# A change to a kernel

A Trainium2 kernel in raw Bass for eight cores. Each change is traced through the code before it is run; then its result is given, and at the end why.

## The inputs

From the reference program:

~~~python
D_MODEL = 1024
BATCH = 8
SEQ = 2048
DEPTH = 4
DEC_BATCH = 128
DEC_SEQ = 4
PAST_LEN = 16384
D_MIX = D_MODEL
D_POOL = D_MIX // 4
POOL_WINDOWS = (2, 4, 8, 16)
POOL_GROUPS = len(POOL_WINDOWS)
POOL_GC = D_POOL // POOL_GROUPS
POOL_PAST = max(POOL_WINDOWS) - 1
D_SCONV = (D_MIX - D_POOL) // 2
D_CCONV = D_MIX - D_POOL - D_SCONV
SCONV_K = 3
CCONV_K = 31
FFN_K = 3
D_FF = ((8 * D_MODEL // 3 + 127) // 128) * 128
D_IN = D_POOL + 3 * D_SCONV + 2 * D_CCONV
EPS = 1e-6
def setup_inputs(seed: int = 0) -> dict:
    key = jax.random.key(seed)
    ks = iter(jax.random.split(key, 32))
    def nrm(shape, s):
        return jax.random.normal(next(ks), shape, jnp.float32) * s
    return {
        "x_prompt": nrm((BATCH, SEQ, D_MODEL), 1.0),
        "x_sample": nrm((DEC_BATCH, DEC_SEQ, D_MODEL), 1.0),
        "c_prompt": nrm((BATCH, D_MODEL), 1.0),
        "c_sample": nrm((DEC_BATCH, D_MODEL), 1.0),
        "state_pool": nrm((DEPTH, DEC_BATCH, POOL_PAST, D_POOL), 1.0),
        "state_sconv": nrm((DEPTH, DEC_BATCH, SCONV_K - 1, D_SCONV), 1.0),
        "state_cconv": nrm((DEPTH, DEC_BATCH, CCONV_K - 1, D_CCONV), 0.5),
        "state_ffn": nrm((DEPTH, DEC_BATCH, FFN_K - 1, 2 * D_FF), 1.0),
        "w_ada": nrm((DEPTH, D_MODEL, 6 * D_MODEL), 0.5 * D_MODEL ** -0.5),
        "b_ada": nrm((DEPTH, 6 * D_MODEL), 0.01),
        "g_mix_pre": 1.0 + nrm((DEPTH, D_MODEL), 0.05),
        "g_mix_post": 1.0 + nrm((DEPTH, D_MODEL), 0.05),
        "g_ffn_pre": 1.0 + nrm((DEPTH, D_MODEL), 0.05),
        "g_ffn_post": 1.0 + nrm((DEPTH, D_MODEL), 0.05),
        "w_in": nrm((DEPTH, D_MODEL, D_IN), D_MODEL ** -0.5),
        "pool_w": nrm((DEPTH, POOL_GROUPS, POOL_GC, POOL_GC), POOL_GC ** -0.5),
        "pool_scale": 1.0 + nrm((DEPTH, D_POOL), 0.1),
        "sconv_w": nrm((DEPTH, SCONV_K, D_SCONV), SCONV_K ** -0.5),
        "cconv_w": nrm((DEPTH, CCONV_K, D_CCONV), CCONV_K ** -0.5),
        "cconv_b": nrm((DEPTH, D_CCONV), 0.01),
        "cln_g": 1.0 + nrm((DEPTH, D_CCONV), 0.05),
        "cln_b": nrm((DEPTH, D_CCONV), 0.01),
        "w_out": nrm((DEPTH, D_MIX, D_MODEL), D_MIX ** -0.5),
        "w_up": nrm((DEPTH, D_MODEL, 2 * D_FF), D_MODEL ** -0.5),
        "ffn_conv_w": nrm((DEPTH, FFN_K, 2 * D_FF), FFN_K ** -0.5),
        "w_down": nrm((DEPTH, D_FF, D_MODEL), D_FF ** -0.5),
    }
~~~

## The kernel

This version passes the check below. Parts that the changes do not touch are left out, as marked.

~~~python
import numpy as np
import concourse.bass as bass
import concourse.mybir as mybir
from concourse.bass_utils import run_bass_kernel_spmd
F32 = mybir.dt.float32
BF16 = mybir.dt.bfloat16
AF = mybir.ActivationFunctionType
ALU = mybir.AluOpType
NCORES = 8
D = 1024
KC = 8
DEPTH = 4
SEQ = 2048
NS = 64
DP, DS, DC, DFF = 256, 384, 384, 2816
DIN = 2176
NFC = 44
NPAIR = 22
EPS = 1e-6
NPC = 512
NPIECE = SEQ // NPC
NCOL = NPC + NS
HP, HS, HC, HF = 15, 2, 30, 2
RPW = NPC + 28
OT_P, OT_S = 0, 2 * (HP + NS)
OT_C = OT_S + 3 * (HS + 32)
OT_F = OT_C + 3 * (HC + NS)
NOT = OT_F + NFC * (HF + 32)
PO = {}
_o = 0
for _n, _r in (("b_ada", 48), ("g_mix_pre", 8), ("g_mix_post", 8), ("g_ffn_pre", 8), ("g_ffn_post", 8),
               ("pool_scale", 2), ("sconv_w", 9), ("cconv_w", 96), ("cconv_b", 3), ("cln_g", 3),
               ("cln_b", 3), ("ffn_conv_w", 132)):
    PO[_n] = _o
    _o += _r
NPT = _o
# ... lines 37 to 43 stand in the diff
    return NPC if seg == "p" else NS
class Done:
    def __init__(self, nc, name, known, step=1):
        self.sem, self.name, self.step, self.known = nc.alloc_semaphore(name), name, step, known
        self.value, self.made = 0, {}
    def inc(self, key):
        self.value += self.step
        self.made[key] = self.value
        return self.sem
    def at(self, key):
        if self.known is None:
            return self.made.get(key, self.step)
        return self.known[self.name][key]
class Queue:
    def __init__(self, engine):
        self.engine, self.past = engine, {}
    def wait_ge(self, done, key):
        v = done.at(key)
        if self.past.get(done.name, 0) < v:
            self.engine.wait_ge(done.sem, v)
            self.past[done.name] = v
class Banks:
    def __init__(self, banks):
        self.banks, self.groups, self.of = banks, [], {}
    def take(self, g):
        n = len(self.groups)
        self.of[g] = self.banks[n % len(self.banks)]
        self.groups.append(g)
        return self.of[g], (self.groups[n - len(self.banks)] if n >= len(self.banks) else None)
def program(nc, known):
    def din(name, shape):
        return nc.dram_tensor(name, list(shape), F32, kind="ExternalInput").ap()
    def dout(name, shape):
        return nc.dram_tensor(name, list(shape), F32, kind="ExternalOutput").ap()
    xp_d = din("xp", [NPIECE, 128, KC * NPC])
    xs_d = din("xs", [128, KC * NS])
    cc_d = din("cc", [128, KC * 17])
    stp_d = din("st_pool", [DEPTH, 128, 2 * 16 * HP])
    sts_d = din("st_sconv", [DEPTH, 128, 3 * 16 * HS])
    stc_d = din("st_cconv", [DEPTH, 128, 3 * 16 * (HC + 4)])
    stf_d = din("st_ffn", [DEPTH, 128, NFC * 16 * HF])
    wada_d = din("w_ada", [DEPTH, 16, 128, KC * 384])
    pt_d = din("ptab", [128, DEPTH * NPT])
    win_d = {name: din(f"w_in_{name}", [DEPTH, 128, KC * n]) for name, c0, n in WIN_PARTS}
    pw_d = din("pool_w", [2, 64, DEPTH * 2 * 64])
# ... lines 89 to 94 stand in the diff
    oop_d = dout("o_old_pool", [DEPTH, 128, 2 * 16 * HP])
    ooc_d = dout("o_old_cconv", [DEPTH, 128, 3 * 16 * (HC + 4)])
    nwords = 53100
    arena = nc.alloc_sbuf_tensor("arena", [128, nwords], F32)
    psum = nc.alloc_psum_tensor("psum", [128, 4096], F32)
    top = [0]
    def alloc(words):
        lo = top[0]
        top[0] += words
        assert top[0] <= nwords, top[0]
        return lo
# ... lines 106 to 108 left out
    def new(words, dt=F32):
        return at(alloc(words), words, dt)
# ... lines 111 to 119 left out
    CAT = chunks(hc_lo + KC * NCOL // 2, KC, BF16)
# ... lines 121 to 137 left out
    HALO_S = [new(3 * HS).rearrange("p (c n) -> p c n", c=3) for _ in range(DEPTH)]
    HALO_C = [new(3 * HC // 2, BF16).rearrange("p (c n) -> p c n", c=3) for _ in range(DEPTH)]
    HALO_F = [new(NFC * HF // 2, BF16).rearrange("p (c r) -> p c r", c=NFC) for _ in range(DEPTH)]
    MODT = new(48 * 17).rearrange("p (c s) -> p c s", c=48)
    UPSP = new(2 * 16 * HP).rearrange("p (c b r) -> p c b r", c=2, r=HP)
    ZSP = new(3 * 16 * HS).rearrange("p (c b r) -> p c b r", c=3, r=HS)
    UPS = new(NFC * 16 * HF // 2, BF16).rearrange("p (c b r) -> p c b r", c=NFC, b=16)
    OT = new(NOT)
    TAIL_P = OT[:, OT_P:OT_S].rearrange("p (c n) -> p c n", c=2)
    TAIL_S = OT[:, OT_S:OT_C].rearrange("p (c n) -> p c n", c=3)
    GT = OT[:, OT_C:OT_F].rearrange("p (c n) -> p c n", c=3)
    FST = OT[:, OT_F:NOT].rearrange("p (c n) -> p c n", c=NFC)
    def padded(lo, hist, dt):
# ... lines 151 to 164 stand in the diff
    GATE = [at(vq_lo + i * NCOL, NCOL) for i in range(2)]
    CA = at(vq_lo + 2 * NCOL, NCOL)
    LNM, LNR = new(512), new(512)
    CW = new(96 * 16, BF16).rearrange("p (k n) -> p k n", k=96)
    RP = [new(4 * RPW // 2, BF16).rearrange("p (g n) -> p g n", g=4) for _ in range(3)]
    RPS = [at(hc_lo + i * 2 * 16 * (HC + 4), 2 * 16 * (HC + 4), BF16).rearrange("p (g n) -> p g n", g=4) for i in range(2)]
    m_hi = top[0]
    top[0] = m_lo
    UPB = [padded(alloc((HF + NPC + 16 * (HF + 4)) // 2), HF, BF16) for _ in range(NUPB)]
    ACC = [new(NCOL) for _ in range(NACC)]
    top[0] = max(top[0], m_hi)
    bank = [psum[:, i * 512:(i + 1) * 512] for i in range(8)]
    ring = Banks([bank[i] for i in (0, 1, 2, 3, 4, 6)])
    STAT = {"p": bank[5], "s": bank[7][:, 0:NS]}
    def pcol(l, name, idx):
        o = PO[name] + idx
        return PT[:, l, o:o + 1]
# ... lines 182 to 185 left out
    def by4(ap):
        return ap.rearrange("p (b j) -> p b j", j=4)
    pe_done, act_done, dve_done = Done(nc, "pe_done", known), Done(nc, "act_done", known), Done(nc, "dve_done", known)
    pool_done = Done(nc, "pool_done", known)
    pt_in, cc_in, xs_in = Done(nc, "pt_in", known, 16), Done(nc, "cc_in", known, 16), Done(nc, "xs_in", known, 16)
    x_in = [Done(nc, f"x_in{k}", known, 16) for k in range(KC)]
    y_out = [Done(nc, f"y_out{k}", known, 16) for k in range(KC)]
    ys_out = Done(nc, "ys_out", known, 16)
    stp_in, sts_in, stc_in, stf_in = [Done(nc, name, known, 16) for name in ("stp_in", "sts_in", "stc_in", "stf_in")]
# ... lines 195 to 205 stand in the diff
    wplan = []
    def plan_mod(l, blk):
        wplan.append((("ada", l, blk), wada_d[l, blk], KC, 384, ("mod", l, blk)))
    for blk in range(16):
        plan_mod(0, blk)
    for q in range(NPIECE):
        seg = segs_of(q)[-1]
        for l in range(DEPTH):
            for name, c0, n in WIN_PARTS:
# ... lines 215 to 246 left out
    def pe_program():
        def take(g):
            out, before = ring.take(g)
            if before is not None:
                pe.wait_ge(FREED_BY[before[0]], ("free", before))
            return out
        def wait_weights(key):
            pe.wait_ge(w_in[windex[key] % NWS], key)
        def group(g, seg, nk, lhs, rhs, split=None):
# ... lines 256 to 260 left out
            ins.then_inc(pe_done.inc(g), 1)
        def stat(n, seg, k):
# ... lines 263 to 265 left out
            nc.tensor.matmul(STAT[seg], lhsT=ones_b, rhs=sq_buf((n, seg, k)), start=(k == 0), stop=(k == KC - 1)
                             ).then_inc(pe_done.inc(("st", n, seg, k)), 1)
        def mod_block(l, blk):
# ... lines 269 to 275 left out
            ins.then_inc(pe_done.inc(("mod", l, blk)), 1)
# ... lines 277 to 279 left out
        def out_proj(l, q, sub, nk, src, wname):
            n = (l, q, f"post{sub}")
            for mo in range(KC):
                key = (wname, l, q, mo)
                wait_weights(key)
                wv = wview(key)
                for seg in segs_of(q):
                    split = None
                    if sub == 0 and mo == 0:
                        for c in range(2):
                            pe.wait_ge(act_done, ("cat", l, q, c, seg))
                        for c in range(2, 5):
                            pe.wait_ge(dve_done, ("cat", l, q, c, seg))
                        for c in range(5, 8):
                            pe.wait_ge(act_done, ("cat", l, q, c, seg))
# ... lines 295 to 303 left out
        def mix(l, q):
            segs = segs_of(q)
# ... lines 306 to 308 left out
            def project(name, c, first=False):
                wait_weights((name, l, q))
                wv = wview((name, l, q))
                for seg in segs:
                    split = None
                    if first and seg == "p":
                        wait_h(l, q, 0, range(4))
                        split = (4, lambda: wait_h(l, q, 0, range(4, KC)))
                    if first and seg == "s":
# ... lines 318 to 331 stand in the diff
                    if seg == "p":
                        pe.wait_ge(rp_in[c], ("rp", l, q, c))
                    else:
                        pe.wait_ge(rps_in[c % 2], ("rps", l, c))
                    out = take(("cv", l, q, c, seg))
                    for i in range(8):
                        for g in range(4):
                            if seg == "p":
                                rhs = RP[c][:, g, 4 * i:4 * i + NPC]
# ... lines 341 to 344 left out
                    ins.then_inc(pe_done.inc(("cv", l, q, c, seg)), 1)
# ... lines 346 to 358 left out
        def ffn(l, q):
            segs = segs_of(q)
# ... lines 361 to 385 left out
    def act_program():
        def run(out, in_, func, **kw):
            return nc.scalar.activation(out=out, in_=in_, func=func, **kw)
        def square(n, seg, k, src):
            i = sq_index[(n, seg, k)]
            if i >= NSQ:
                n0, s0, k0 = sq_order[i - NSQ]
                act.wait_ge(pe_done, ("st", n0, s0, k0))
            return run(sq_buf((n, seg, k)), src, AF.Square)
        def root(n, seg):
            act.wait_ge(pe_done, ("st", n, seg, KC - 1))
# ... lines 397 to 401 left out
        def prenorm(l, q, sub):
            n = (l, q, f"pre{sub}")
            for seg in segs_of(q):
                for k in range(KC):
                    if l == 0 and sub == 0:
                        if seg == "p":
                            act.wait_ge(x_in[k], ("x", q, k))
                        else:
                            act.wait_ge(xs_in, ("xs",))
# ... lines 411 to 417 left out
            if l == 0 and sub == 0 and q:
                for k in range(KC):
                    act.wait_ge(y_out[k], ("y", q - 1, k))
# ... lines 421 to 424 left out
        def out_proj(l, q, sub, dst):
            n = (l, q, f"post{sub}")
            for mo in range(KC):
                for seg in segs_of(q):
                    g = (f"o{sub}", l, q, mo, seg)
                    act.wait_ge(pe_done, g)
                    src = ring.of[g][:, 0:ncols(seg)]
                    if seg == "p":
                        run(dst[seg][mo], src, AF.Identity, scale=dvc(l, 3 * sub + 2, mo)).then_inc(act_done.inc(("y", n, mo, seg)), 1)
                    else:
                        run(dst[seg][mo], src, AF.Copy).then_inc(act_done.inc(("y", n, mo, seg)), 1)
                    square(n, seg, mo, src).then_inc(act_done.inc(("sq", n, seg, mo)), 1)
# ... lines 437 to 439 left out
        def mix(l, q):
            segs, last = segs_of(q), q == NPIECE - 1
            prenorm(l, q, 0)
            def gate(name, i, c, func, scale=1.0):
                if i >= 2:
                    act.wait_ge(dve_done, ("gate_read", l, q, i - 2, segs[-1]))
                for seg in segs:
                    g = (name, l, q, c, seg)
                    act.wait_ge(pe_done, g)
# ... lines 449 to 457 stand in the diff
                for seg in segs:
                    g = ("up", l, q, ch, seg)
                    act.wait_ge(pe_done, g)
                    if seg == "p":
# ... lines 462 to 468 stand in the diff
                    o, n = (0, NPC) if seg == "p" else (NPC, NS)
                    act.wait_ge(pe_done, g)
                    run(VB[:, c, o:o + n], ring.of[g][:, 0:n], AF.Identity, bias=pcol(l, "cconv_b", c)
                        ).then_inc(act_done.inc(("vb", l, q, c, seg)), 1)
                    act_done.made[("free", g)] = act_done.value
                    act.wait_ge(act_done, ("vb", l, q, c, seg))
                    run(VQ[:, c, o:o + n], VB[:, c, o:o + n], AF.Square).then_inc(act_done.inc(("vq", l, q, c, seg)), 1)
            for ch in range(2):
                for seg in segs:
                    g = ("pm", l, q, ch, seg)
                    act.wait_ge(pe_done, g)
                    run(CAT[seg][ch], ring.of[g][:, 0:ncols(seg)], AF.Identity, scale=pcol(l, "pool_scale", ch)
                        ).then_inc(act_done.inc(("cat", l, q, ch, seg)), 1)
                    act_done.made[("free", g)] = act_done.value
            for seg in segs:
# ... lines 484 to 488 left out
                for c in range(3):
                    act.wait_ge(dve_done, ("ln", l, q, c, seg))
                    run(CAT[seg][5 + c], VB[:, c, o:o + n], AF.Silu, bias=pcol(l, "cln_b", c), scale=pcol(l, "cln_g", c)
                        ).then_inc(act_done.inc(("cat", l, q, 5 + c, seg)), 1)
            out_proj(l, q, 0, MX)
        def ffn(l, q):
            segs, first, last = segs_of(q), q == 0, q == NPIECE - 1
            prenorm(l, q, 1)
            for j in range(NPAIR):
                for gv in range(2):
# ... lines 499 to 501 left out
                    if i >= NUPB:
                        act.wait_ge(dve_done, ("tap", l, q, i - NUPB, segs[-1]))
# ... lines 504 to 510 left out
                    act.wait_ge(pe_done, g)
                    src = ring.of[g]
                    if first and i == 0:
                        act.wait_ge(dve_done, ("zero_f", l))
                    run(U[:, HF:HF + NPC], src, AF.Copy).then_inc(act_done.inc(("uc", l, q, i)), 1)
# ... lines 516 to 523 left out
                    if "s" in segs:
                        gs = ("u", l, q, j, gv, "s")
# ... lines 526 to 552 left out
    def dve_program():
# ... lines 554 to 576 left out
        def postnorm(l, q, sub, src):
# ... lines 578 to 580 left out
            for k in range(KC):
# ... lines 582 to 584 left out
                v.tensor_tensor(out=TN[k % NTN][:, 0:NPC], in0=src["p"][k], in1=RS["p"], op=ALU.mult).then_inc(dve_done.inc(("t", n, k)), 1)
# ... lines 586 to 590 left out
            if "s" in segs_of(q):
# ... lines 592 to 594 left out
                v.tensor_tensor(out=t, in0=src["sall"], in1=per_token_rs(), op=ALU.mult).then_inc(dve_done.inc(("ts", n, 0)), 1)
                dve_done.made[("rs_read", n, "p")] = dve_done.value
                dve.wait_ge(dve_done, ("ts", n, 0))
                v.tensor_tensor(out=t4, in0=t4, in1=per_token(l, 3 * sub + 2), op=ALU.mult).then_inc(dve_done.inc(("ts", n, 1)), 1)
                dve.wait_ge(dve_done, ("ts", n, 1))
                v.tensor_tensor(out=X["sall"], in0=X["sall"], in1=t, op=ALU.add).then_inc(dve_done.inc(("x", l, q, sub, 0, "s")), 1)
# ... lines 601 to 609 left out
        def mod_block(l, blk):
            g = ("mod", l, blk)
            dve.wait_ge(pe_done, g)
            o = PO["b_ada"] + blk * 3
            v.tensor_tensor(out=MODT[:, blk * 3:blk * 3 + 3, :], in0=ring.of[g][:, 0:51].rearrange("p (c s) -> p c s", c=3),
                            in1=PT[:, l, o:o + 3].unsqueeze(2).to_broadcast([128, 3, 17]), op=ALU.add).then_inc(dve_done.inc(("free", g)), 1)
        def mod_finish(l):
            dve.wait_ge(dve_done, ("free", ("mod", l, 15)))
            dv = DVA[l]
            for sub, (gpre, gpost) in enumerate((("g_mix_pre", "g_mix_post"), ("g_ffn_pre", "g_ffn_post"))):
# ... lines 620 to 625 left out
                v.tensor_scalar(out=dv[:, 3 * sub + 2], in0=MODT[:, m0 + 16:m0 + 24, :], scalar1=32.0, scalar2=None, op0=ALU.mult
                                ).then_inc(dve_done.inc(("dv", l, sub, 1)), 1)
                dve.wait_ge(dve_done, ("dv", l, sub, 0))
                v.tensor_tensor(out=dv[:, 3 * sub], in0=dv[:, 3 * sub], in1=gp, op=ALU.mult)
                dve.wait_ge(dve_done, ("dv", l, sub, 1))
                v.tensor_tensor(out=dv[:, 3 * sub + 2], in0=dv[:, 3 * sub + 2], in1=gq, op=ALU.mult).then_inc(dve_done.inc(("dva", l, sub)), 1)
        def mix(l, q):
            segs, first, last = segs_of(q), q == 0, q == NPIECE - 1
# ... lines 634 to 706 stand in the diff
                else:
                    gs = ("ga", l, q, c, "s")
                    dve.wait_ge(pe_done, gs)
                    dve.wait_ge(act_done, ("free", ("gb", l, q, c, "s")))
                    a4, s4 = by4(ring.of[gs][:, 0:NS]), by4(sg[:, NPC:NCOL])
                    dve.wait_ge(stc_in, ("stc", l, 2))
                    v.tensor_scalar(out=Gs[:, :, 0:HC], in0=Gs[:, :, 0:HC], scalar1=2.0, scalar2=None, op0=ALU.mult)
                    v.scalar_tensor_tensor(out=Gs[:, :, HC:HC + 4], in0=s4, scalar=1.0, in1=a4, op0=ALU.add, op1=ALU.mult
                                           ).then_inc(dve_done.inc(("glus", l, q, c)), 1)
                    if c == 0 and l:
                        dve.wait_ge(ot_out["c"], ("c", l - 1))
                    v.scalar_tensor_tensor(out=GT[:, c, 0:HC], in0=sg[:, NPC - HC:NPC], scalar=1.0, in1=ring.of[g][:, NPC - HC:NPC],
                                           op0=ALU.add, op1=ALU.mult)
                    v.scalar_tensor_tensor(out=GT[:, c, HC:HC + NS].rearrange("p (j b) -> p j b", j=4), in0=s4.rearrange("p b j -> p j b"),
                                           scalar=1.0, in1=a4.rearrange("p b j -> p j b"), op0=ALU.add, op1=ALU.mult
                                           ).then_inc(dve_done.inc(("tail_c2", l, c)), 1)
                    dve.wait_ge(dve_done, ("tail_c2", l, c))
                    v.tensor_scalar(out=GT[:, c, :], in0=GT[:, c, :], scalar1=0.5, scalar2=None, op0=ALU.mult
# ... lines 725 to 732 stand in the diff
                else:
                    v.tensor_copy(out=UPx[0][:, 0:HP], in_=HALO_P[l][:, ch, :]).then_inc(dve_done.inc(("uph", l, q, ch)), 1)
                dve.wait_ge(dve_done, ("uph", l, q, ch))
                dve.wait_ge(act_done, ("free", ("up", l, q, ch, "p")))
                if not last:
                    v.tensor_copy(out=HALO_P[l][:, ch, :], in_=UPx[0][:, NPC:NPC + HP]).then_inc(dve_done.inc(("halo_p", l, q, ch)), 1)
                if "s" in segs:
                    dve.wait_ge(stp_in, ("stp", l))
                    v.tensor_copy(out=UPx[1][:, :, 0:HP], in_=UPSP[:, ch]).then_inc(dve_done.inc(("ups", l, q, ch)), 1)
                    dve_done.made[("upsp_read", l, ch)] = dve_done.value
                    dve.wait_ge(dve_done, ("ups", l, q, ch))
                    dve.wait_ge(act_done, ("free", ("up", l, q, ch, "s")))
                for seg in segs:
# ... lines 746 to 758 left out
                    for half, ws in ((0, w1), (1, w2)):
# ... lines 760 to 764 left out
                        else:
                            ins = v.scalar_tensor_tensor(out=PLS[ch][pr, 0:NPC], in0=ws[pr, HP:n], scalar=iw, in1=e[pr, HP:n],
                                                         op0=ALU.mult, op1=ALU.subtract)
                            if first:
                                ins.then_inc(dve_done.inc(("pls0", l, ch, half)), 1)
                                v.tensor_tensor(out=TN[half][pr, 0:HP], in0=ws[pr, HP:2 * HP], in1=invcnt[pr, ch, :], op=ALU.mult
                                                ).then_inc(dve_done.inc(("plst", l, ch, half)), 1)
                                dve.wait_ge(dve_done, ("plst", l, ch, half))
                                ins = v.tensor_tensor(out=PLS[ch][pr, 0:HP], in0=TN[half][pr, 0:HP], in1=e[pr, HP:2 * HP], op=ALU.subtract)
                    ins.then_inc(dve_done.inc(("pls", l, q, ch, seg)), 1)
                    dve_done.made[("up_read", l, q, ch)] = dve_done.value
                if last:
                    if ch == 0 and l:
                        dve.wait_ge(ot_out["p"], ("p", l - 1))
                    v.tensor_copy(out=TAIL_P[:, ch, 0:HP], in_=UPx[0][:, NPC:NPC + HP])
# ... lines 780 to 785 stand in the diff
                dve.wait_ge(pe_done, ("ln1", l, q, seg))
                v.tensor_scalar(out=LNM[:, 0:n], in0=s1, scalar1=1.0 / DC, scalar2=None, op0=ALU.mult
                                ).then_inc(dve_done.inc(("free", ("ln1", l, q, seg))), 1)
                dve.wait_ge(dve_done, ("free", ("ln1", l, q, seg)))
                v.tensor_tensor(out=t, in0=LNM[:, 0:n], in1=LNM[:, 0:n], op=ALU.mult).then_inc(dve_done.inc(("lnt", l, q, seg)), 1)
                dve.wait_ge(dve_done, ("lnt", l, q, seg))
                dve.wait_ge(pe_done, ("ln2", l, q, seg))
                v.scalar_tensor_tensor(out=LNR[:, 0:n], in0=s2, scalar=1.0 / DC, in1=t, op0=ALU.mult, op1=ALU.subtract
# ... lines 794 to 796 left out
                for c in range(3):
# ... lines 798 to 800 left out
                    v.tensor_tensor(out=vb, in0=vb, in1=LNR[:, 0:n], op=ALU.mult).then_inc(dve_done.inc(("ln", l, q, c, seg)), 1)
            postnorm(l, q, 0, MX)
        def ffn(l, q):
            segs, first = segs_of(q), q == 0
# ... lines 805 to 809 left out
            for j in range(NPAIR):
                for gv in range(2):
# ... lines 812 to 814 left out
                    for kk in (1, 0):
                        wk = pcol(l, "ffn_conv_w", kk * NFC + ci)
                        for seg in segs:
# ... lines 818 to 821 left out
                            dst = acc[:, 0:NPC] if seg == "p" else by4(acc[:, NPC:NCOL])
                            v.scalar_tensor_tensor(out=dst, in0=U[:, kk:kk + NPC] if seg == "p" else Us[:, :, kk:kk + 4], scalar=wk, in1=dst,
                                                   op0=ALU.mult, op1=ALU.add
                                                   ).then_inc(dve_done.inc(("tap1" if kk else "tap", l, q, i, seg)), 1)
                nn = NCOL if "s" in segs else NPC
                dve.wait_ge(act_done, ("silu", l, q, j))
                dve.wait_ge(dve_done, ("tap", l, q, 2 * j + 1, segs[-1]))
                v.tensor_tensor(out=AA["full"][:, j, 0:nn], in0=ACC[(2 * j) % NACC][:, 0:nn], in1=ACC[(2 * j + 1) % NACC][:, 0:nn],
                                op=ALU.mult).then_inc(dve_done.inc(("a", l, q, j)), 1)
# ... lines 831 to 835 left out
        dve.wait_ge(pool_done, ("iota",))
# ... lines 837 to 841 left out
        v.tensor_tensor(out=eye[:, 0:64], in0=eye[:, 0:64], in1=eye[:, 64:128], op=ALU.add).then_inc(dve_done.inc(("id2",)), 1)
        dve.wait_ge(dve_done, ("id2",))
        v.tensor_tensor(out=eye[:, 0:32], in0=eye[:, 0:32], in1=eye[:, 32:64], op=ALU.add).then_inc(dve_done.inc(("id3",)), 1)
        dve.wait_ge(dve_done, ("id3",))
        v.tensor_scalar(out=eye32, in0=eye[:, 0:32], scalar1=0.5, scalar2=None, op0=ALU.mult).then_inc(dve_done.inc(("eye",)), 1)
# ... lines 847 to 859 left out
        dve.wait_ge(pt_in, ("pt",))
# ... lines 861 to 868 left out
    def pool_program():
        nc.gpsimd.iota(TN[0][:, 0:128].bitcast(mybir.dt.int32), pattern=[[1, 128]], base=0, channel_multiplier=-1
                       ).then_inc(pool_done.inc(("iota",)), 1)
        pool.wait_ge(dve_done, ("pw0",))
        for h in range(2):
            nc.gpsimd.dma_start(out=PW[64 * h:64 * h + 64, :, :, 64 * h:64 * h + 64], in_=pw_d[h].rearrange("p (l c n) -> p l c n", l=DEPTH, c=2)
                                ).then_inc(pw_in.inc(("pw", h)), 16)
        for i, (key, src, nk, n, _) in enumerate(wplan):
            s = i % NWS
            before = wplan[i - NWS] if i >= NWS else None
            if key[0] == "wo" and key[2] == NPIECE - 1 and key[3] == 4:
                l = key[1]
# ... lines 881 to 891 stand in the diff
                    if before is not None:
                        last = before[4]
                        if before[0][0] == "wu":
                            last = last[:4] + (g,) + last[5:]
                        pool.wait_ge(pe_done, last)
                    nc.gpsimd.dma_start(out=whalf(key, g).rearrange("p k c -> p (k c)"), in_=src[g]).then_inc(wh_in[s][g].inc(key), 16)
                continue
            if before is not None:
# ... lines 900 to 905 stand in the diff
            last = q == NPIECE - 1
            for k in range(KC):
                if q:
                    sp.wait_ge(dve_done, ("x", DEPTH - 1, q - 1, 1, k, "p"))
                nc.sync.dma_start(out=X["p"][k], in_=xp_d[q, :, k * NPC:(k + 1) * NPC]).then_inc(x_in[k].inc(("x", q, k)), 16)
                if q:
                    nc.sync.dma_start(out=yp_d[q - 1, :, k * NPC:(k + 1) * NPC], in_=FF["p"][k]).then_inc(y_out[k].inc(("y", q - 1, k)), 16)
            if last:
                nc.sync.dma_start(out=X["sall"], in_=xs_d.rearrange("p (k n) -> p k n", k=KC)).then_inc(xs_in.inc(("xs",)), 16)
            for l in range(DEPTH):
                if last:
                    if l:
                        sp.wait_ge(dve_done, ("upsp_read", l - 1, 1))
                    nc.sync.dma_start(out=UPSP.rearrange("p c b r -> p (c b r)"), in_=stp_d[l]).then_inc(stp_in.inc(("stp", l)), 16)
                    nc.sync.dma_start(out=ZSP.rearrange("p c b r -> p (c b r)"), in_=sts_d[l]).then_inc(sts_in.inc(("sts", l)), 16)
                elif q == 1:
                    nc.sync.dma_start(out=oop_d[l], in_=stp_d[l]).then_inc(copied.inc(("p", l)), 16)
# ... lines 923 to 951 stand in the diff
                    nc.sync.dma_start(out=ot_d[l, :, OT_F:NOT], in_=OT[:, OT_F:NOT]).then_inc(ot_out["f"].inc(("f", l)), 16)
        q = NPIECE - 1
        for k in range(KC):
            sp.wait_ge(dve_done, ("x", DEPTH - 1, q, 1, k, "p"))
            nc.sync.dma_start(out=yp_d[q, :, k * NPC:(k + 1) * NPC], in_=FF["p"][k]).then_inc(y_out[k].inc(("y", q, k)), 16)
        sp.wait_ge(dve_done, ("x", DEPTH - 1, q, 1, 0, "s"))
        nc.sync.dma_start(out=ys_d.rearrange("p (k n) -> p k n", k=KC), in_=X["sall"]).then_inc(ys_out.inc(("ys",)), 16)
        for done in (*y_out, ys_out, *ot_out.values(), copied):
            nc.sync.wait_ge(done.sem, done.value)
# ... lines 961 to 966 left out
def build():
    known = program(bass.Bass("TRN2", target_bir_lowering=False), None)
# ... lines 969 to 1032 left out
        for i, (lo, hi, n, hist, new) in enumerate(((OT_P, OT_S, 2, HP, 4), (OT_S, OT_C, 3, HS, 2), (OT_C, OT_F, 3, HC, 4),
                                                    (OT_F, NOT, NFC, HF, 2))):
# ... lines 1035 to 1041 left out
    return tuple(lay(o.astype(np.float32)) for o in outs)
~~~

## The check

Each version is built for the chip and then run in the instruction-level simulator with its race detector on. The run must end, and the outputs must be finite and agree with the reference within bounds. A version can fail by a data race, a semaphore race, a deadlock, NaN or inf, wrong values, a read of memory that it has not written, or a refusal by the build. The simulator fills memory that was never written with NaN and refuses most reads of bytes that still belong to an earlier tile.

## Change 1, to the kernel above

~~~diff
--- before.py
+++ after.py
@@ -37,7 +37,7 @@
 NWS = 5
 WSLOT = 1536
 NUPB, NACC, NTN, NSQ = 6, 8, 4, 3
-WIN_PARTS = (("hb", 256, 384), ("cg", 1024, 384), ("bg", 640, 384), ("ga", 1408, 384), ("gb", 1792, 384), ("up", 0, 256))
+WIN_PARTS = (("gb", 1792, 384), ("ga", 1408, 384), ("up", 0, 256), ("hb", 256, 384), ("cg", 1024, 384), ("bg", 640, 384))
 def segs_of(q):
     return ("p", "s") if q == NPIECE - 1 else ("p",)
 def ncols(seg):
@@ -89,6 +89,8 @@
     wout_d = din("w_out", [DEPTH, KC, 128, KC * 128])
     wup_d = din("w_up", [DEPTH, NPAIR, 2, 128, KC * 128])
     wdn_d = din("w_down", [DEPTH, KC, 128, NPAIR * 128])
+    gl_d = nc.dram_tensor("gated_rows", [3, 128, HC + NPC], BF16).ap()
+    gls_d = nc.dram_tensor("gated_rows_s", [3, 128, 16 * (HC + 4)], BF16).ap()
     yp_d = dout("yp", [NPIECE, 128, KC * NPC])
     ys_d = dout("ys", [128, KC * NS])
     ot_d = dout("o_tail", [DEPTH, 128, NOT])
@@ -151,14 +153,15 @@
         n = hist + NPC + 16 * (hist + 4)
         ap = at(lo, n if dt == F32 else n // 2, dt)
         return ap[:, 0:hist + NPC], ap[:, hist + NPC:n].rearrange("p (b j) -> p b j", j=hist + 4)
+    GLS = [new(8 * (HC + 4), BF16).rearrange("p (b j) -> p b j", j=HC + 4) for _ in range(3)]
     m_lo = top[0]
-    pw_, zw_, gw_ = HP + NPC + 16 * (HP + 4), HS + NPC + 16 * (HS + 4), (HC + NPC + 16 * (HC + 4)) // 2
+    pw_, zw_ = HP + NPC + 16 * (HP + 4), HS + NPC + 16 * (HS + 4)
     UPx = padded(alloc(pw_), HP, F32)
     W1 = padded(alloc(pw_), HP, F32)
     W2 = padded(alloc(pw_), HP, F32)
     PLS = [new(NCOL // 2, BF16) for _ in range(2)]
     ZB = [padded(alloc(zw_), HS, F32) for _ in range(2)]
-    GL = [padded(alloc(gw_), HC, BF16) for _ in range(3)]
+    GL = [(new((HC + NPC) // 2, BF16), GLS[c]) for c in range(3)]
     VB = new(3 * NCOL).rearrange("p (c n) -> p c n", c=3)
     vq_lo = alloc(3 * NCOL)
     VQ = at(vq_lo, 3 * NCOL).rearrange("p (c n) -> p c n", c=3)
@@ -195,11 +198,13 @@
     ot_out = {part: Done(nc, f"ot_out_{part}", known, 16) for part in "pscf"}
     copied = Done(nc, "copied", known, 16)
     rp_in = [Done(nc, f"rp_in{c}", known, 16) for c in range(3)]
+    gl_out = [Done(nc, f"gl_out{c}", known, 16) for c in range(3)]
+    gls_out = [Done(nc, f"gls_out{c}", known, 16) for c in range(3)]
     rps_in = [Done(nc, f"rps_in{i}", known, 16) for i in range(2)]
     pw_in = Done(nc, "pw_in", known, 16)
     w_in = [Done(nc, f"w_in{i}", known, 16) for i in range(NWS)]
     wh_in = [[Done(nc, f"wh_in{i}_{g}", known, 16) for g in range(2)] for i in range(NWS)]
-    dones = [*rp_in, *rps_in, pe_done, act_done, dve_done, pool_done, pt_in, cc_in, xs_in, *x_in, *y_out, ys_out, stp_in, sts_in, stc_in, stf_in,
+    dones = [*gl_out, *gls_out, *rp_in, *rps_in, pe_done, act_done, dve_done, pool_done, pt_in, cc_in, xs_in, *x_in, *y_out, ys_out, stp_in, sts_in, stc_in, stf_in,
              *ot_out.values(), copied, pw_in, *w_in,
              *[h for s in wh_in for h in s]]
     pe, act, dve, pool, sp = Queue(nc.tensor), Queue(nc.scalar), Queue(nc.vector), Queue(nc.gpsimd), Queue(nc.sync)
@@ -318,14 +323,14 @@
                         pe.wait_ge(dve_done, ("hs", l, q, 0))
                     group((name, l, q, c, seg), seg, KC, lambda k: wv[:, k, c * 128:(c + 1) * 128], lambda k: H[seg][k], split)
             for c in range(3):
-                project("hb", c, first=(c == 0))
-                project("cg", c)
-                project("bg", c)
-            for c in range(3):
-                project("gb", c)
+                project("gb", c, first=(c == 0))
                 project("ga", c)
             for ch in range(2):
                 project("up", ch)
+            for c in range(3):
+                project("hb", c)
+                project("cg", c)
+                project("bg", c)
             for c in range(3):
                 pe.wait_ge(dve_done, ("cw", l, q))
                 for seg in segs:
@@ -449,9 +454,7 @@
                     dst = GATE[i % 2][:, 0:NPC] if seg == "p" else GATE[i % 2][:, NPC:NCOL]
                     run(dst, ring.of[g][:, 0:ncols(seg)], func, scale=scale).then_inc(act_done.inc(("free", g)), 1)
             for c in range(3):
-                gate("hb", c, c, AF.Copy)
-            for c in range(3):
-                gate("gb", 3 + c, c, AF.Tanh, 0.5)
+                gate("gb", c, c, AF.Tanh, 0.5)
             for ch in range(2):
                 if ch:
                     act.wait_ge(dve_done, ("up_read", l, q, 0))
@@ -462,7 +465,9 @@
                         run(UPx[0][:, HP:HP + NPC], ring.of[g], AF.Copy).then_inc(act_done.inc(("free", g)), 1)
                     else:
                         run(UPx[1][:, :, HP:HP + 4], by4(ring.of[g][:, 0:NS]), AF.Copy).then_inc(act_done.inc(("free", g)), 1)
-            act.wait_ge(dve_done, ("gate_read", l, q, 5, segs[-1]))
+            for c in range(3):
+                gate("hb", 3 + c, c, AF.Copy)
+            act.wait_ge(dve_done, ("cat", l, q, 4, segs[-1]))
             for c in range(3):
                 for seg in segs:
                     g = ("cv", l, q, c, seg)
@@ -634,73 +639,19 @@
             prenorm(l, q, 0)
             taps(l, q)
             for c in range(3):
-                Z, Zs = ZB[c % 2]
-                if first:
-                    v.memset(Z[:, 0:HS], 0.0).then_inc(dve_done.inc(("zh", l, q, c)), 1)
-                else:
-                    v.tensor_copy(out=Z[:, 0:HS], in_=HALO_S[l][:, c, :]).then_inc(dve_done.inc(("zh", l, q, c)), 1)
-                g = ("cg", l, q, c, "p")
-                dve.wait_ge(pe_done, g)
-                dve.wait_ge(act_done, ("free", ("hb", l, q, c, "p")))
-                v.tensor_tensor(out=Z[:, HS:HS + NPC], in0=ring.of[g], in1=GATE[c % 2][:, 0:NPC], op=ALU.mult
-                                ).then_inc(dve_done.inc(("z", l, q, c)), 1)
-                dve_done.made[("free", g)] = dve_done.value
-                dve_done.made[("gate_read", l, q, c, "p")] = dve_done.value
-                if "s" in segs:
-                    gs = ("cg", l, q, c, "s")
-                    dve.wait_ge(sts_in, ("sts", l))
-                    v.tensor_copy(out=Zs[:, :, 0:HS], in_=ZSP[:, c])
-                    dve.wait_ge(pe_done, gs)
-                    dve.wait_ge(act_done, ("free", ("hb", l, q, c, "s")))
-                    v.tensor_tensor(out=Zs[:, :, HS:HS + 4], in0=by4(ring.of[gs][:, 0:NS]), in1=by4(GATE[c % 2][:, NPC:NCOL]), op=ALU.mult
-                                    ).then_inc(dve_done.inc(("zs", l, q, c)), 1)
-                    dve_done.made[("free", gs)] = dve_done.value
-                    dve_done.made[("gate_read", l, q, c, "s")] = dve_done.value
-                dve.wait_ge(dve_done, ("z", l, q, c))
-                if not last:
-                    v.tensor_copy(out=HALO_S[l][:, c, :], in_=Z[:, NPC:NPC + HS]).then_inc(dve_done.inc(("halo_s", l, q, c)), 1)
-                for seg in segs:
-                    dst = CA[:, 0:NPC] if seg == "p" else by4(CA[:, NPC:NCOL])
-                    if seg == "s":
-                        dve.wait_ge(dve_done, ("zs", l, q, c))
-                    for kk in range(3):
-                        src = Z[:, kk:kk + NPC] if seg == "p" else Zs[:, :, kk:kk + 4]
-                        wk = pcol(l, "sconv_w", kk * 3 + c)
-                        if kk == 0:
-                            v.tensor_scalar(out=dst, in0=src, scalar1=wk, scalar2=None, op0=ALU.mult
-                                            ).then_inc(dve_done.inc(("ca", l, q, c, seg, kk)), 1)
-                        else:
-                            dve.wait_ge(dve_done, ("ca", l, q, c, seg, kk - 1))
-                            v.scalar_tensor_tensor(out=dst, in0=src, scalar=wk, in1=dst, op0=ALU.mult, op1=ALU.add
-                                                   ).then_inc(dve_done.inc(("ca", l, q, c, seg, kk)), 1)
-                if last:
-                    if c == 0 and l:
-                        dve.wait_ge(ot_out["s"], ("s", l - 1))
-                    v.tensor_copy(out=TAIL_S[:, c, 0:HS], in_=Z[:, NPC:NPC + HS])
-                    v.tensor_copy(out=TAIL_S[:, c, HS:HS + 32].rearrange("p (j b) -> p j b", j=2),
-                                  in_=Zs[:, :, HS + 2:HS + 4].rearrange("p b j -> p j b")).then_inc(dve_done.inc(("tail_s", l, c)), 1)
-                for seg in segs:
-                    g = ("bg", l, q, c, seg)
-                    dve.wait_ge(pe_done, g)
-                    dve.wait_ge(dve_done, ("ca", l, q, c, seg, 2))
-                    v.tensor_tensor(out=CAT[seg][2 + c], in0=ring.of[g][:, 0:ncols(seg)],
-                                    in1=CA[:, 0:NPC] if seg == "p" else CA[:, NPC:NCOL], op=ALU.mult
-                                    ).then_inc(dve_done.inc(("cat", l, q, 2 + c, seg)), 1)
-                    dve_done.made[("free", g)] = dve_done.value
-            for c in range(3):
                 G, Gs = GL[c]
                 if first:
                     v.memset(G[:, 0:HC], 0.0)
                 else:
                     v.tensor_copy(out=G[:, 0:HC], in_=HALO_C[l][:, c, :])
                 g = ("ga", l, q, c, "p")
-                sg = GATE[(3 + c) % 2]
+                sg = GATE[c % 2]
                 dve.wait_ge(pe_done, g)
                 dve.wait_ge(act_done, ("free", ("gb", l, q, c, "p")))
                 v.scalar_tensor_tensor(out=G[:, HC:HC + NPC], in0=sg[:, 0:NPC], scalar=1.0, in1=ring.of[g], op0=ALU.add, op1=ALU.mult
                                 ).then_inc(dve_done.inc(("glu", l, q, c)), 1)
                 dve_done.made[("free", g)] = dve_done.value
-                dve_done.made[("gate_read", l, q, 3 + c, "p")] = dve_done.value
+                dve_done.made[("gate_read", l, q, c, "p")] = dve_done.value
                 if not last:
                     dve.wait_ge(dve_done, ("glu", l, q, c))
                     v.tensor_copy(out=HALO_C[l][:, c, :], in_=G[:, NPC:NPC + HC]).then_inc(dve_done.inc(("halo_c", l, q, c)), 1)
@@ -725,8 +676,8 @@
                                     ).then_inc(dve_done.inc(("tail_c", l, c)), 1)
                     dve_done.made[("free", g)] = dve_done.value
                     dve_done.made[("free", gs)] = dve_done.value
-                    dve_done.made[("gate_read", l, q, 3 + c, "p")] = dve_done.value
-                    dve_done.made[("gate_read", l, q, 3 + c, "s")] = dve_done.value
+                    dve_done.made[("gate_read", l, q, c, "p")] = dve_done.value
+                    dve_done.made[("gate_read", l, q, c, "s")] = dve_done.value
             for ch in range(2):
                 if first:
                     v.memset(UPx[0][:, 0:HP], 0.0).then_inc(dve_done.inc(("uph", l, q, ch)), 1)
@@ -780,6 +731,60 @@
                     v.tensor_copy(out=TAIL_P[:, ch, HP:HP + NS].rearrange("p (j b) -> p j b", j=4),
                                   in_=UPx[1][:, :, HP:HP + 4].rearrange("p b j -> p j b")).then_inc(dve_done.inc(("tail_p", l, ch)), 1)
                     dve_done.made[("up_read", l, q, ch)] = dve_done.value
+            for c in range(3):
+                Z, Zs = ZB[c % 2]
+                if first:
+                    v.memset(Z[:, 0:HS], 0.0).then_inc(dve_done.inc(("zh", l, q, c)), 1)
+                else:
+                    v.tensor_copy(out=Z[:, 0:HS], in_=HALO_S[l][:, c, :]).then_inc(dve_done.inc(("zh", l, q, c)), 1)
+                g = ("cg", l, q, c, "p")
+                dve.wait_ge(pe_done, g)
+                dve.wait_ge(act_done, ("free", ("hb", l, q, c, "p")))
+                v.tensor_tensor(out=Z[:, HS:HS + NPC], in0=ring.of[g], in1=GATE[(3 + c) % 2][:, 0:NPC], op=ALU.mult
+                                ).then_inc(dve_done.inc(("z", l, q, c)), 1)
+                dve_done.made[("free", g)] = dve_done.value
+                dve_done.made[("gate_read", l, q, 3 + c, "p")] = dve_done.value
+                if "s" in segs:
+                    gs = ("cg", l, q, c, "s")
+                    dve.wait_ge(sts_in, ("sts", l))
+                    v.tensor_copy(out=Zs[:, :, 0:HS], in_=ZSP[:, c])
+                    dve.wait_ge(pe_done, gs)
+                    dve.wait_ge(act_done, ("free", ("hb", l, q, c, "s")))
+                    v.tensor_tensor(out=Zs[:, :, HS:HS + 4], in0=by4(ring.of[gs][:, 0:NS]), in1=by4(GATE[(3 + c) % 2][:, NPC:NCOL]), op=ALU.mult
+                                    ).then_inc(dve_done.inc(("zs", l, q, c)), 1)
+                    dve_done.made[("free", gs)] = dve_done.value
+                    dve_done.made[("gate_read", l, q, 3 + c, "s")] = dve_done.value
+                dve.wait_ge(dve_done, ("z", l, q, c))
+                if not last:
+                    v.tensor_copy(out=HALO_S[l][:, c, :], in_=Z[:, NPC:NPC + HS]).then_inc(dve_done.inc(("halo_s", l, q, c)), 1)
+                for seg in segs:
+                    dst = CA[:, 0:NPC] if seg == "p" else by4(CA[:, NPC:NCOL])
+                    if seg == "s":
+                        dve.wait_ge(dve_done, ("zs", l, q, c))
+                    for kk in range(3):
+                        src = Z[:, kk:kk + NPC] if seg == "p" else Zs[:, :, kk:kk + 4]
+                        wk = pcol(l, "sconv_w", kk * 3 + c)
+                        if kk == 0:
+                            v.tensor_scalar(out=dst, in0=src, scalar1=wk, scalar2=None, op0=ALU.mult
+                                            ).then_inc(dve_done.inc(("ca", l, q, c, seg, kk)), 1)
+                        else:
+                            dve.wait_ge(dve_done, ("ca", l, q, c, seg, kk - 1))
+                            v.scalar_tensor_tensor(out=dst, in0=src, scalar=wk, in1=dst, op0=ALU.mult, op1=ALU.add
+                                                   ).then_inc(dve_done.inc(("ca", l, q, c, seg, kk)), 1)
+                if last:
+                    if c == 0 and l:
+                        dve.wait_ge(ot_out["s"], ("s", l - 1))
+                    v.tensor_copy(out=TAIL_S[:, c, 0:HS], in_=Z[:, NPC:NPC + HS])
+                    v.tensor_copy(out=TAIL_S[:, c, HS:HS + 32].rearrange("p (j b) -> p j b", j=2),
+                                  in_=Zs[:, :, HS + 2:HS + 4].rearrange("p b j -> p j b")).then_inc(dve_done.inc(("tail_s", l, c)), 1)
+                for seg in segs:
+                    g = ("bg", l, q, c, seg)
+                    dve.wait_ge(pe_done, g)
+                    dve.wait_ge(dve_done, ("ca", l, q, c, seg, 2))
+                    v.tensor_tensor(out=CAT[seg][2 + c], in0=ring.of[g][:, 0:ncols(seg)],
+                                    in1=CA[:, 0:NPC] if seg == "p" else CA[:, NPC:NCOL], op=ALU.mult
+                                    ).then_inc(dve_done.inc(("cat", l, q, 2 + c, seg)), 1)
+                    dve_done.made[("free", g)] = dve_done.value
             for seg in segs:
                 o, n = (0, NPC) if seg == "p" else (NPC, NS)
                 s1, s2, t = ring.of[("ln1", l, q, seg)][:, 0:n], ring.of[("ln2", l, q, seg)][:, 0:n], TN[2][:, 0:n]
@@ -881,11 +886,13 @@
                 if l:
                     pool.wait_ge(act_done, ("acc", l - 1, NPIECE - 1, 2 * NPAIR - 1, "s"))
                 nc.gpsimd.dma_start(out=UPS.rearrange("p c b r -> p (c b r)"), in_=stf_d[l]).then_inc(stf_in.inc(("stf", l)), 16)
-            if key == ("up", key[1], NPIECE - 1):
-                l = key[1]
-                pool.wait_ge(pe_done, ("o1", l - 1, NPIECE - 1, KC - 1, "s") if l else ("o1", DEPTH - 1, NPIECE - 2, KC - 1, "p"))
+            if key[0] == "wd" and key[3] == 0 and (key[2] == NPIECE - 1 or key[1:3] == (DEPTH - 1, NPIECE - 2)) and key[1:3] != (DEPTH - 1, NPIECE - 1):
+                l = key[1] + 1 if key[2] == NPIECE - 1 else 0
                 for c in range(3):
-                    nc.gpsimd.dma_start(out=GL[c][1].rearrange("p b j -> p (b j)"), in_=stc_d[l, :, c * 544:(c + 1) * 544]
+                    if l:
+                        pool.wait_ge(pe_done, ("cv", l - 1, NPIECE - 1, c, "s"))
+                for c in range(3):
+                    nc.gpsimd.dma_start(out=GLS[c].rearrange("p b j -> p (b j)"), in_=stc_d[l, :, c * 544:(c + 1) * 544]
                                         ).then_inc(stc_in.inc(("stc", l, c)), 16)
             if key[0] == "wu":
                 for g in range(2):
@@ -900,6 +907,13 @@
                 pool.wait_ge(pe_done, before[4])
             nc.gpsimd.dma_start(out=wview(key).rearrange("p k c -> p (k c)"), in_=src).then_inc(w_in[s].inc(key), 16)
     def sp_program():
+        def fours(l, q, c):
+            sp.wait_ge(gl_out[c], ("gl", l, q, c))
+            for t in range(4):
+                n = RPW - (t == 3)
+                nc.sync.dma_start(out=RP[c][32 * t:32 * t + 32, :, 0:n], in_=gl_d[c].rearrange("(g p) n -> p g n", g=4)[:, :, t:t + n]
+                                  ).then_inc(rp_in[c].inc(("rp", l, q, c)), 16)
+        before = None
         nc.sync.dma_start(out=CIN, in_=cc_d).then_inc(cc_in.inc(("cc",)), 16)
         nc.sync.dma_start(out=PT.rearrange("p l n -> p (l n)"), in_=pt_d).then_inc(pt_in.inc(("pt",)), 16)
         for q in range(NPIECE):
@@ -923,29 +937,33 @@
                     nc.sync.dma_start(out=ooc_d[l], in_=stc_d[l]).then_inc(copied.inc(("c", l)), 16)
                 for c in range(3):
                     sp.wait_ge(dve_done, ("glu", l, q, c))
-                    if not last:
-                        sp.wait_ge(dve_done, ("halo_c", l, q, c))
-                    for g in range(4):
+                    if before:
+                        sp.wait_ge(rp_in[c], ("rp", *before, c))
+                    nc.sync.dma_start(out=gl_d[c], in_=GL[c][0]).then_inc(gl_out[c].inc(("gl", l, q, c)), 16)
+                    if c:
+                        fours(l, q, c - 1)
+                fours(l, q, 2)
+                before = (l, q)
+                if last:
+                    for c in range(3):
+                        sp.wait_ge(dve_done, ("glus", l, q, c))
+                        if l:
+                            sp.wait_ge(rps_in[c % 2], ("rps", l - 1, c))
+                        nc.sync.dma_start(out=gls_d[c], in_=GLS[c].rearrange("p b j -> p (b j)")).then_inc(gls_out[c].inc(("gls", l, c)), 16)
+                    sp.wait_ge(pe_done, ("bg", l, q, 2, "s"))
+                    for c in range(3):
+                        if c == 2:
+                            sp.wait_ge(pe_done, ("cv", l, q, 0, "s"))
+                        sp.wait_ge(gls_out[c], ("gls", l, c))
                         for t in range(4):
-                            n = RPW - (t == 3)
-                            nc.sync.dma_start(out=RP[c][32 * t:32 * t + 32, g, 0:n], in_=GL[c][0][32 * g:32 * g + 32, t:t + n]
-                                              ).then_inc(rp_in[c].inc(("rp", l, q, c)), 16)
-                if last:
+                            n = 16 * (HC + 4) - t
+                            nc.sync.dma_start(out=RPS[c % 2][32 * t:32 * t + 32, :, 0:n],
+                                              in_=gls_d[c].rearrange("(g p) n -> p g n", g=4)[:, :, t:t + n]
+                                              ).then_inc(rps_in[c % 2].inc(("rps", l, c)), 16)
                     sp.wait_ge(dve_done, ("tail_s", l, 2))
                     nc.sync.dma_start(out=ot_d[l, :, OT_S:OT_C], in_=OT[:, OT_S:OT_C]).then_inc(ot_out["s"].inc(("s", l)), 16)
                     sp.wait_ge(dve_done, ("tail_c", l, 2))
                     nc.sync.dma_start(out=ot_d[l, :, OT_C:OT_F], in_=OT[:, OT_C:OT_F]).then_inc(ot_out["c"].inc(("c", l)), 16)
-                    sp.wait_ge(pe_done, ("up", l, q, 1, "s"))
-                    for c in range(3):
-                        if c == 2:
-                            sp.wait_ge(pe_done, ("cv", l, q, 0, "s"))
-                        sp.wait_ge(dve_done, ("glus", l, q, c))
-                        for g in range(4):
-                            for t in range(4):
-                                n = 16 * (HC + 4) - t
-                                nc.sync.dma_start(out=RPS[c % 2][32 * t:32 * t + 32, g, 0:n],
-                                                  in_=GL[c][1][32 * g:32 * g + 32].rearrange("p b j -> p (b j)")[:, t:t + n]
-                                                  ).then_inc(rps_in[c % 2].inc(("rps", l, c)), 16)
                     sp.wait_ge(dve_done, ("tail_p", l, 1))
                     nc.sync.dma_start(out=ot_d[l, :, OT_P:OT_S], in_=OT[:, OT_P:OT_S]).then_inc(ot_out["p"].inc(("p", l)), 16)
                     sp.wait_ge(act_done, ("fst", l, NPAIR - 1, 1))
~~~

### Trace

1. The diff, in order.
- `WIN_PARTS`: reordered to gb, ga, up, hb, cg, bg; sets weight-slot order.
- `gl_d` [3,128,542] and `gls_d` [3,128,544]: new bf16 DRAM scratch.
- SBUF: `GLS` (3 × 272 words) before `m_lo`; `GL` shrinks to 271 words each; VB, VQ and later buffers move.
- Semaphores `gl_out`, `gls_out`, listed in `dones`.
- PE: gb/ga, up, then hb/cg/bg.
- ACT: gates gb (i=0..2), up, hb (i=3..5); the VQ guard becomes `("cat", l, q, 4, segs[-1])`.
- DVE: the short convolution moves after the pool block; gate parities are swapped.
- Pool: the state load goes to `GLS`, triggered at a `wd` key.
- SP: RP and RPS are filled through DRAM; `halo_c` wait dropped; RPS waits on bg.

2. Space and overlays. `new(8 * (HC + 4), BF16)` is 272 words, so 544 bf16 = 16 × 34. Three add 816 words. GL falls from 3 × 543 to 3 × 271, which removes 816. From `m_lo`: UPx, W1, W2 3 × 831 = 2493; PLS to 3069; ZB to 4289; GL to 5102; VB to 6830; VQ from 6830. UPB and ACC take 6 × 305 + 8 × 576 = 6438. They still end inside VB and below VQ, so `m_hi` decides the top as before and the total is unchanged. RP stays outside the ACC overlay.

3. ACC[4] and ACC[5] now cover GL. Can an FFN write to ACC overtake a GL read? The GL readers are `halo_c` on DVE and the new DMA. ACT waits for `cat` 4, which DVE increments after `halo_c`. The DMA is followed by `sp.wait_ge(gl_out[c], ...)`, the RP DMAs, PE's wait on `rp_in`, cv, and ACT's wait on cv. Both are ordered before the FFN. In the other direction, `G[:, 0:HC]` is the first DVE write into GL of the next mix; DVE has by then waited for every `silu` and, through a later increment of its own `dve_done`, for the last product. Closed.

4. Weight slots. Six parts use five slots, so bg reuses the slot of gb. PE finishes gb, c=2 before its first bg, so a load of bg that waits for gb's last use cannot block. The rule that forms the last-use key is in lines left out; with parts named by key the new order is consistent with PE's use. `win_d` is a dictionary by name.

5. Ring of six banks, piece "p", counting from the first mix group: gb0, ga0, gb1, ga1, gb2, ga2 are 0 to 5; up0 waits for gb0, up1 for ga0, hb0 for gb1, cg0 for ga1, bg0 for gb2, hb1 for ga2, cg1 for up0, bg1 for up1, hb2 for hb0, cg2 for cg0, bg2 for bg0, cv0 for hb1. Does any freeing engine wait on a later group? ACT up1 waits for `up_read` of ch 0, which DVE makes after up0; DVE ch 1 needs up1, already possible. ACT hb follows. DVE then takes cg0 and bg0. No cycle. With "s", twelve groups cover gb and ga; ga0p is freed at `tail_c`, which needs only ga0s, gb0s, `stc_in` and the previous layer's `ot_out`. At cv0p the six predecessors are hb2, cg2 and bg2 in both segments, all freed without cv. So ACT waiting for `cat` 4 before evacuating cv does not block PE.

6. Gate buffers. gb uses GATE[0], [1], [0]; DVE reads `GATE[c % 2]`. hb with i=3,4,5 uses [1], [0], [1]; DVE reads `GATE[(3 + c) % 2]`, the same. hb i=3 waits for `gate_read` 1, i=4 for 2, i=5 for 3; on the last piece the value is moved to after `tail_c`, which reads `sg` last. CA and GATE share VQ's words: the last reader is now the bg product, `("cat", ..., 4, segs[-1])`, exactly the key ACT waits for before VQ.

7. The GL bounce. `GL[c][0]` has 30 + 512 = 542 columns, all written by the memset or halo copy and by `glu`, whose increment SP awaits; `halo_c` only reads G, so its removed wait ordered two reads. `gl_d[c]` is therefore full. Slices: t=0 is 0:540, t=2 is 2:542, t=3 is 3:542. The view gives [32, 4, n] for destination `RP[c][32 * t:32 * t + 32, :, 0:n]`; partition comes from dim 0 alone, as the Trainium skill's SBUF page requires. Rows and groups match the old `32 * g:32 * g + 32`. Column 539 for t=3 is still not written by the DMA; its initialisation is in lines left out, and its address stays free of overlays.

8. DRAM order. The skill's DMA page states that two DMAs on one queue are not ordered, only the full semaphore count is. Write then read: `fours` waits for `gl_out`. Read then rewrite: `sp.wait_ge(rp_in[c], ("rp", *before, c))` waits for all four DMAs, 64 per round; the first round has `before = None`. For (l,q) = (1,0), c=0, the wait is 64 and the next four raise it to 128. No increment of the next round can fill an unfinished count. The DMAs rewrite RP itself only after `glu`, which needs PE's ga, behind the earlier cv on PE.

9. The GLS load. The condition picks `wd` keys (3,2,0) for l=0 and (0,3,0), (1,3,0), (2,3,0) for l=1..3, excluding (3,3): four loads, one per layer, before each use. For l>0 it waits for cv of l-1 in "s", c=0..2. Does that cover readers of GLS? cv waits for `rps_in`, which follows `gls_out`, which follows the DMA reading GLS; DVE's scaling and `glus` precede that DMA. Closed. `stc_in` reaches 48(l+1) and DVE awaits key ("stc", l, 2). The fp32-to-bf16 cast remains on the gpsimd queue, where casts are allowed.

10. RPS. It lies in H: 2 × 1088 = 2176 words of 2304. Last H reader on PE is now bg, c=2, "s", and SP waits for precisely that. RPS[0] is reused for c=2 after cv c=0 "s". `gls_d[c]` is rewritten after `rps_in[c % 2]` of l-1; each load awaits `gls_out`. Slices end at 544. The t=3 slice writes 0:541, while b=15 with i=7 could touch column 541; the exact operand is left out. In H these bytes are older finite values, written by prenorm, so nothing new is unwritten.

11. A moved read needing care: ZSP. Its reload is guarded by `upsp_read` of l-1, ch 1, which now comes before DVE's `in_=ZSP[:, c]`. Can the load of layer l overwrite ZSP early? SP has already passed `sp.wait_ge(dve_done, ("tail_s", l, 2))` in layer l-1, and DVE issues that increment after the c=2 ZSP copy, with the `z`/`zs`/`ca` waits between. The suspicion closes on SP's program order.

12. SP now waits for bg and cv 0 before `tail_s`. DVE of this layer waits only for `ot_out` of l-1, issued earlier by SP, so no cycle arises.

13. Weighing: no fault is found. The riskiest access is the ZSP reload whose named guard no longer covers it; the earlier `tail_s` wait closes it. The remaining risk is in left-out weight-key and initialisation lines. The forecast is that the version passes.

Verdict before the run: it passes the check (chance of passing: 86 in 100).

### Result

The version passed the check. It also gave the right result on a Trainium2 chip.

## Why change 1 passed

A near version failed with a data race:

~~~text
RaceCondition: Single-core race (core 0)
WRITE(arena) without proper synchronization with prior op READ(arena) which is PE instruction #12177, but this WRITE is only synchronized with PE instructions through #12176. The current op is SDMA packets on HWDGE queue of SP (qSPDynamicHW) engines 0,1,2,3,4,5,6,7,8,9,10,11,12,13,14,15 (#269 on engine 0).
Prior Instruction I-14622 :  PE Matmult out=[dt.float32@psum_set:[[4096, 128], [1, 512]]] in=[dt.bfloat16@arena_set+9216:[[106200, 128], [1, 512]], dt.bfloat16@arena_set+37504:[[106200, 128], [1, 128]]] start_tensor_calc=True stop_tensor_calc=False tile_size=(128, 128) tile_position=(0, 0) 
[cut]
~~~

From that version to this one:

~~~diff
--- before.py
+++ after.py
@@ -951,9 +951,5 @@
                             sp.wait_ge(rps_in[c % 2], ("rps", l - 1, c))
                         nc.sync.dma_start(out=gls_d[c], in_=GLS[c].rearrange("p b j -> p (b j)")).then_inc(gls_out[c].inc(("gls", l, c)), 16)
-                    sp.wait_ge(dve_done, ("tail_s", l, 2))
-                    nc.sync.dma_start(out=ot_d[l, :, OT_S:OT_C], in_=OT[:, OT_S:OT_C]).then_inc(ot_out["s"].inc(("s", l)), 16)
-                    sp.wait_ge(dve_done, ("tail_c", l, 2))
-                    nc.sync.dma_start(out=ot_d[l, :, OT_C:OT_F], in_=OT[:, OT_C:OT_F]).then_inc(ot_out["c"].inc(("c", l)), 16)
-                    sp.wait_ge(pe_done, ("up", l, q, 1, "s"))
+                    sp.wait_ge(pe_done, ("bg", l, q, 2, "s"))
                     for c in range(3):
                         if c == 2:
@@ -965,4 +961,8 @@
                                               in_=gls_d[c].rearrange("(g p) n -> p g n", g=4)[:, :, t:t + n]
                                               ).then_inc(rps_in[c % 2].inc(("rps", l, c)), 16)
+                    sp.wait_ge(dve_done, ("tail_s", l, 2))
+                    nc.sync.dma_start(out=ot_d[l, :, OT_S:OT_C], in_=OT[:, OT_S:OT_C]).then_inc(ot_out["s"].inc(("s", l)), 16)
+                    sp.wait_ge(dve_done, ("tail_c", l, 2))
+                    nc.sync.dma_start(out=ot_d[l, :, OT_C:OT_F], in_=OT[:, OT_C:OT_F]).then_inc(ot_out["c"].inc(("c", l)), 16)
                     sp.wait_ge(dve_done, ("tail_p", l, 1))
                     nc.sync.dma_start(out=ot_d[l, :, OT_P:OT_S], in_=OT[:, OT_P:OT_S]).then_inc(ot_out["p"].inc(("p", l)), 16)
~~~

H and RPS share words: `RPS` is built from `hc_lo`, 2 × 1088 = 2176 words, and step 10's 2304 words hold H. The easiest place to break is therefore the first `RPS` DMA on SP. The change makes PE run `project("up", ch)` before hb, cg and bg, so "up" is no longer the last reader of H. The line that keeps it right is `sp.wait_ge(pe_done, ("bg", l, q, 2, "s"))`.

The near version waited for `("up", l, q, 1, "s")` there, as the kernel before the change does. That was enough when up was projected last. Its preceding `tail_s` wait also implied PE progress: DVE's c=2 tail follows `zs`, which waits for `("cg", l, q, 2, "s")`. So SP was ordered through cg, c=2, and bg, c=2 was left uncovered.

The message fits. PE is synchronised through #12176, and read #12177 is a `Matmult` with 512 moving columns, `start_tensor_calc=True` and `stop_tensor_calc=False`. That is likely the k=0 matmul of `("bg", l, q, 2, "p")`; the message names no group. The writer is an SP DMA, likely to `RPS`.

The deciding rule comes from code and message: a DMA may overwrite an overlay only once it is ordered after its last reader, here by SP's wait on bg, c=2.

The trace in hindsight. Step 10 decided it: it names "Last H reader on PE is now bg, c=2" and the wait for it, which is what the near version lacked.

Three statements are false, none of them in a way that changes the verdict. Step 1: "VB, VQ and later buffers move". `GLS` adds 816 words before `m_lo` and GL gives back 816, so VB and everything after it keep their addresses; UPx to ZB, GL, UPB and ACC move. Step 6 says that `tail_c` reads `sg` last: the operation that increments `tail_c` only scales `GT` by 0.5, and the last reader of `sg` is the one before it, which increments `tail_c2`; the value is still taken after that read. Step 12 says that DVE waits only for `ot_out` of l-1: it also waits for `sts_in` and `stp_in` of this layer, but SP issues those loads before the waits on bg and cv, so there is still no cycle.

Steps 4, 7 and 10 rest partly on left-out lines: the weight key, column 539 of RP, and the old finite bytes in RPS. The pass settles these for the simulator, and the chip result was also right. Step 13 ranks the ZSP reload as riskiest; the near version failed at RPS.

To carry over. When a reordering of matmul groups changes which one reads a buffer last, check every DMA that overlays that buffer for a wait on the new last reader, and check what other waits on that queue, such as a later engine's tail copy, already imply.
